# A change to a kernel

A Trainium2 kernel in raw Bass for eight cores. Each change is traced through the code before it is run; then its result is given, and at the end why.

## The inputs

From the reference program:

~~~python
D_MODEL = 1024
BATCH = 8
SEQ = 4096
DEPTH = 1
HEAD_DIM = 64
DIL_GROUPS = ((128, 1), (512, 4), (2048, 16))
DIL_HEADS = 4
DIL_WIDTH = len(DIL_GROUPS) * DIL_HEADS * HEAD_DIM
DIL_OUT = DIL_HEADS * HEAD_DIM
SWA_Q_HEADS = 16
SWA_KV_HEADS = 2
SWA_REP = SWA_Q_HEADS // SWA_KV_HEADS
SWA_WINDOW = 128
SWA_Q_WIDTH = SWA_Q_HEADS * HEAD_DIM
SWA_KV_WIDTH = SWA_KV_HEADS * HEAD_DIM
N_ALIBI_HEADS = SWA_Q_HEADS + len(DIL_GROUPS) * DIL_HEADS
ATTN_BLOCK = 128
SPLIT_SIZES = (DIL_WIDTH, DIL_WIDTH, DIL_WIDTH, SWA_Q_WIDTH, SWA_KV_WIDTH, SWA_KV_WIDTH, D_MODEL, D_MODEL)
SPLIT_POINTS = tuple(sum(SPLIT_SIZES[:i + 1]) for i in range(len(SPLIT_SIZES) - 1))
IN_COLS = sum(SPLIT_SIZES)
N_EXPERTS = 32
TOP_K = 4
D_FF = 1024
SWIGLU_LIMIT = 7.0
SWIGLU_ALPHA = 1.702
MOE_BLOCK = 128
LN_EPS = 1e-5
DEEPNORM_ALPHA = (2 * DEPTH) ** 0.25
DEEPNORM_BETA = (8 * DEPTH) ** -0.25
NEG_INF = -1e30
def setup_inputs(seed: int = 0) -> dict:
    key = jax.random.key(seed)
    ks = jax.random.split(key, 20)
    f32 = jnp.float32
    beta = DEEPNORM_BETA
    col_scale = jnp.concatenate([
        jnp.ones((2 * DIL_WIDTH,), f32), jnp.full((DIL_WIDTH,), beta, f32),
        jnp.ones((SWA_Q_WIDTH + SWA_KV_WIDTH,), f32), jnp.full((SWA_KV_WIDTH,), beta, f32),
        jnp.ones((2 * D_MODEL,), f32)])
    nrm = lambda k, shape: jax.random.normal(k, shape, f32)
    return {
        "x": nrm(ks[0], (BATCH, SEQ, D_MODEL)),
        "w_in": nrm(ks[1], (DEPTH, D_MODEL, IN_COLS)) * (D_MODEL ** -0.5) * col_scale,
        "sinks": 0.5 * nrm(ks[2], (DEPTH, SWA_Q_HEADS)),
        "w_proj_a": nrm(ks[3], (DEPTH, DIL_OUT, D_MODEL)) * (DIL_OUT ** -0.5),
        "w_proj_b": nrm(ks[4], (DEPTH, SWA_Q_WIDTH, D_MODEL)) * (SWA_Q_WIDTH ** -0.5),
        "w_out": nrm(ks[5], (DEPTH, D_MODEL, D_MODEL)) * (D_MODEL ** -0.5) * beta,
        "ln1_g": 1.0 + 0.05 * nrm(ks[6], (DEPTH, D_MODEL)),
        "ln1_b": 0.02 * nrm(ks[7], (DEPTH, D_MODEL)),
        "router_w": nrm(ks[8], (DEPTH, D_MODEL, N_EXPERTS)) * (D_MODEL ** -0.5),
        "router_b": 0.01 * nrm(ks[9], (DEPTH, N_EXPERTS)),
        "w_gate": nrm(ks[10], (DEPTH, N_EXPERTS, D_MODEL, D_FF)) * (D_MODEL ** -0.5),
        "b_gate": 0.02 * nrm(ks[11], (DEPTH, N_EXPERTS, D_FF)),
        "w_up": nrm(ks[12], (DEPTH, N_EXPERTS, D_MODEL, D_FF)) * (D_MODEL ** -0.5),
        "b_up": 0.02 * nrm(ks[13], (DEPTH, N_EXPERTS, D_FF)),
        "w_down": nrm(ks[14], (DEPTH, N_EXPERTS, D_FF, D_MODEL)) * (D_FF ** -0.5) * beta,
        "b_down": 0.02 * nrm(ks[15], (DEPTH, N_EXPERTS, D_MODEL)),
        "ln2_g": 1.0 + 0.05 * nrm(ks[16], (DEPTH, D_MODEL)),
        "ln2_b": 0.02 * nrm(ks[17], (DEPTH, D_MODEL)),
    }
~~~

## The kernel

This version passes the check below. Parts that the changes do not touch are left out, as marked.

~~~python
import numpy as np
from contextlib import ExitStack
import concourse.bass as bass
import concourse.mybir as mybir
from concourse.bass_utils import run_bass_kernel_spmd
F32 = mybir.dt.float32
BF16 = mybir.dt.bfloat16
I32 = mybir.dt.int32
U32 = mybir.dt.uint32
AF = mybir.ActivationFunctionType
ALU = mybir.AluOpType
AX = mybir.AxisListType
S = 4096
D = 1024
NT = S // 128
NCORES = 8
ALPHA = 2.0 ** 0.25
LN_EPS = 1e-5
NEG = -1.0e30
NE = 32
CAP = 640
NB = CAP // 128
SG = CAP // 2
NSLOT = NE * CAP
# ... lines 25 to 28 left out
DIL = [1, 1, 4, 16]
def host_consts():
    ident = np.eye(128, dtype=np.float32)
# ... lines 32 to 34 left out
    for m, (maxd, scale) in enumerate(MASKS):
# ... lines 36 to 45 left out
def acc_count(bu):
    na = 0
# ... lines 48 to 50 left out
class Own:
    def __init__(self, sem):
        self.sem, self.n = sem, 0
    def mark(self, inst):
        inst.then_inc(self.sem, 1)
        self.n += 1
def build():
# ... lines 58 to 60 left out
    ident_d = nc.dram_tensor("ident", [128, 128], F32, kind="ExternalInput").ap()
# ... lines 62 to 66 left out
    wpa_d = nc.dram_tensor("w_proj_a", [256, D], F32, kind="ExternalInput").ap()
    wpb_d = nc.dram_tensor("w_proj_b", [D, D], F32, kind="ExternalInput").ap()
    wo_d = nc.dram_tensor("w_out", [D, D], F32, kind="ExternalInput").ap()
    lnp_d = nc.dram_tensor("lnp", [128, 4 * D], F32, kind="ExternalInput").ap()
    rw_d = nc.dram_tensor("router_w", [D, 32], F32, kind="ExternalInput").ap()
    rb_d = nc.dram_tensor("rb", [128, 32], F32, kind="ExternalInput").ap()
    cst_d = nc.dram_tensor("cst", [128, 320], F32, kind="ExternalInput").ap()
    wgate_d = nc.dram_tensor("w_gate", [32, D, D], F32, kind="ExternalInput").ap()
    wup_d = nc.dram_tensor("w_up", [32, D, D], F32, kind="ExternalInput").ap()
    wdown_d = nc.dram_tensor("w_down", [32, D, D], F32, kind="ExternalInput").ap()
    bgu_d = nc.dram_tensor("bgu", [128, 512], F32, kind="ExternalInput").ap()
# ... lines 78 to 84 stand in the diff
            return st.enter_context(nc.sbuf_tensor("sb_" + name, shape, dt))
        def ps(name, shape, dt, st=es):
            return st.enter_context(nc.psum_tensor("ps_" + name, shape, dt))
        def sem(name):
            return es.enter_context(nc.semaphore(name))
# ... lines 90 to 93 left out
        ident = sb("ident", [128, 128], F32)
        identb = sb("identb", [128, 128], BF16)
# ... lines 96 to 98 left out
        idx_all = sb("idx_all", [128, NT * 4], I32)
        gate_all = sb("gate_all", [128, NT * 4], F32)
        cst = sb("cst", [128, 320], F32)
        utri, ones_f, iota_e, ebase = cst[:, 0:128], cst[:, 128:256], cst[:, 256:288], cst[:, 288:320]
        pX = ExitStack()
        xT = sb("xT", [128, 8, S], BF16, pX)
        v_own = Own(sem("v_own"))
# ... lines 106 to 113 left out
        def sp_0(e):
            e.dma_start(out=ident[:], in_=ident_d).then_inc(d_ident, 16)
# ... lines 116 to 150 left out
        with ExitStack() as p1:
            QT = [sb("QT%d" % i, [128, S], BF16, p1) for i in range(2)]
# ... lines 153 to 177 left out
        def pool_1(e):
# ... lines 179 to 183 left out
            for ji, (g, p) in enumerate(JOBS):
                par = ji % 2
# ... lines 186 to 199 left out
        def pe_1(e):
# ... lines 201 to 227 left out
            for ji, (g, p) in enumerate(JOBS):
                par, r, n0 = ji % 2, DIL[g], first_group(ji)
# ... lines 230 to 279 left out
        def evac_to(n):
# ... lines 281 to 289 left out
            dst = QT[ji % 2] if k < 8 else KTd
# ... lines 291 to 295 left out
        def act_1(e):
            for ji, (g, p) in enumerate(JOBS):
                r = DIL[g]
                nbs = NT // r
                for n in range(0 if ji == 0 else first_group(ji), first_group(ji) + (8 if g == 0 else 24), 2):
                    e.wait_ge(s1_pj, n + 1)
                    dst, src = evac_to(n)
# ... lines 303 to 322 left out
        def dve_1(e):
            for ji, (g, p) in enumerate(JOBS):
# ... lines 325 to 327 left out
                for n in range(1 if ji == 0 else first_group(ji) + 1, first_group(ji) + (8 if g == 0 else 24), 2):
                    e.wait_ge(s1_pj, n + 1)
                    dst, src = evac_to(n)
# ... lines 331 to 333 left out
                for qb in range(NT + 1):
# ... lines 335 to 345 left out
                    if qb >= 1 and (qb - 1) % 2 == 1 and g != 1:
                        bu = (32 * ji + qb - 1) // 2
                        e.wait_ge(s1_pv, 2 * bu + 2)
                        if g == 0:
                            b4, half = (bu % 16) // 2, bu % 2
                            si, hs = b4 % 2, slice(half * 256, half * 256 + 256)
# ... lines 352 to 395 left out
        with ExitStack() as p2:
            wg = sb("wg", [128, 8, 2048], BF16, p2)
# ... lines 398 to 405 left out
            sg = sb("sg", [128, 2048], F32, p2)
# ... lines 407 to 413 left out
            stats = sb("stats", [128, 12], F32, p2)
            mv = sb("mv", [128, 8], F32, p2)
            lg = sb("lg", [128, 32], F32, p2)
            top8 = sb("top8", [128, 8], F32, p2)
            idx8 = sb("idx8", [128, 8], U32, p2)
            idxf = sb("idxf", [128, 8], F32, p2)
            negmax = sb("negmax", [128, 1], F32, p2)
            e4 = sb("e4", [128, 4], F32, p2)
            s4 = sb("s4", [128, 2], F32, p2)
            mask = sb("mask", [128, 32], F32, p2)
# ... lines 424 to 431 stand in the diff
        F, CT, CL = B[0:5], B[5:7], B[7]
        d_c2, d_w2, d_x2 = sem("d_c2"), sem("d_w2"), sem("d_x2")
        d_oT = [sem("d_oT%d" % i) for i in range(2)]
# ... lines 435 to 437 left out
        s2_rt, s2_lg, s2_ps = sem("s2_rt"), sem("s2_lg"), sem("s2_pos")
        s2_sg, s2_mTa, s2_yTa, s2_sq, s2_na, s2_yb, s2_e4 = (sem("s2_" + n) for n in
                                                           ("sg", "mTa", "yTa", "sqrt", "na", "ybf", "e4"))
# ... lines 441 to 447 stand in the diff
                            in_=w_in_v[:, :, C_GA + n4 * 512:C_GA + (n4 + 1) * 512]).then_inc(d_w2, 16)
            e.dma_start(out=wpa[:], in_=wpa_d.rearrange("(c p) d -> p c d", p=128)).then_inc(d_w2, 16)
            for hf in range(2):
                hs = slice(hf * 512, (hf + 1) * 512)
                e.dma_start(out=wpb[:, :, hs], in_=wpb_d.rearrange("(c p) d -> p c d", p=128)[:, :, hs]).then_inc(d_w2, 16)
                e.dma_start(out=wo[:, :, hs], in_=wo_d.rearrange("(c p) d -> p c d", p=128)[:, :, hs]).then_inc(d_w2, 16)
        def sp_2w(e):
            e.dma_start(out=cst[:], in_=cst_d).then_inc(d_c2, 16)
            e.dma_start(out=rw[:], in_=rw_d.rearrange("(dc p) e -> p dc e", p=128)).then_inc(d_c2, 16)
            e.dma_start(out=rb[:], in_=rb_d).then_inc(d_c2, 16)
            e.dma_start(out=ln1[:].rearrange("p a d -> p (a d)"), in_=lnp_d[:, 0:2048]).then_inc(d_c2, 16)
        def weights_2(e):
# ... lines 460 to 466 stand in the diff
                        e.wait_ge(s2_p, 4 * (a - 1))
                    e.dma_start(out=oTt[a % 2][:], in_=oT_d[:, :, ts].rearrange("c p t -> p c t")).then_inc(d_oT[a % 2], 16)
# ... lines 469 to 480 stand in the diff
                    n4 = half * 2 + n2
                    if half == 0 and n2 == 0:
                        if a >= 1:
                            e.wait_ge(s2_mTv, a)
                    elif half == 0:
# ... lines 486 to 489 left out
                    for dc in range(8):
# ... lines 491 to 493 left out
            def proj(a, which):
                nck, w_, c0 = (2, wpa, 8) if which == 0 else (8, wpb, 0)
                for hf in range(2):
# ... lines 497 to 500 left out
                    else:
                        e.wait_ge(s2_m, 4 * a + 1 + hf)
# ... lines 503 to 506 left out
            def tail(a):
                for hf in range(2):
                    e.wait_ge(s2_m1, 2 * a + 1 + hf)
# ... lines 510 to 514 left out
                    for c4 in range(4):
                        c = hf * 4 + c4
                        m = e.transpose(out=F[(4, 0)[hf]][:, c4 * 128:(c4 + 1) * 128], in_=m1[:, c * 128:(c + 1) * 128],
                                        identity=ident[:])
# ... lines 519 to 521 left out
                for hf in range(2):
                    e.wait_ge(s2_m, 4 * a + 3 + hf)
# ... lines 524 to 527 left out
            def router_tr(c):
                e.wait_ge(s2_y, c + 1)
# ... lines 530 to 532 left out
                for hf in range(2):
                    for c4 in range(4):
                        k = hf * 4 + c4
                        m = e.transpose(out=CT[hf][:, c4 * 128:(c4 + 1) * 128], in_=y32s[c % 2][:, k * 128:(k + 1) * 128],
                                        identity=ident[:])
                    m.then_inc(s2_rt, 1)
            def logits(c):
                e.wait_ge(s2_yTa, c + 1)
                e.wait_ge(s2_yTv, c + 1)
                if c >= 1:
                    e.wait_ge(s2_clr, c)
                for dc in range(8):
                    m = e.matmul(out=CL[:, 0:32], lhsT=yT[:, dc, :], rhs=rw[:, dc, :], start=(dc == 0), stop=(dc == 7))
                m.then_inc(s2_lg, 1)
# ... lines 547 to 553 stand in the diff
                if a < NT:
                    gates(a, 0)
                    proj(a, 0)
# ... lines 557 to 561 left out
                    logits(c)
                if a < NT:
                    proj(a, 1)
# ... lines 565 to 570 stand in the diff
                a, b, c = s_, s_ - 1, s_ - 2
                if 0 <= b < NT:
                    e.wait_ge(s2_var, b + 1)
                    e.activation(out=mv[:, 2:3], in_=mv[:, 2:3], func=AF.Sqrt).then_inc(s2_sq, 1)
                if a < NT:
                    for n4 in range(2):
# ... lines 577 to 579 left out
                        e.activation(out=sg[:, n4 * 512:(n4 + 1) * 512], in_=F[n4][:], func=AF.Sigmoid).then_inc(s2_sg, 1)
                if c >= 0:
                    e.wait_ge(s2_rt, 2 * c + 1)
                    e.copy(out=yT[:, 0:4, :], in_=CT[0][:].rearrange("p (c t) -> p c t", c=4)).then_inc(s2_yTa, 1)
                if 0 <= b < NT:
                    e.wait_ge(s2_mv, b + 1)
                    e.wait_ge(s2_m1, 2 * b + 2)
                    e.activation(out=m2[:], in_=zts[b % 2][:], func=AF.Identity, scale=mv[:, 3:4],
                                 bias=mv[:, 4:5]).then_inc(s2_na, 1)
                    e.wait_ge(s2_y, b + 1)
                    if b >= 2:
                        e.wait_ge(d_xs2[b % 2], 64 * (b // 2))
                    e.copy(out=ybf[b % 2][:], in_=y32s[b % 2][:]).then_inc(s2_yb, 1)
                if a < NT:
                    for n4 in range(2, 4):
# ... lines 595 to 597 left out
                        e.activation(out=sg[:, n4 * 512:(n4 + 1) * 512], in_=F[n4 - 2][:], func=AF.Sigmoid).then_inc(s2_sg, 1)
                if c >= 0:
                    e.wait_ge(s2_top, c + 1)
                    e.activation(out=e4[:], in_=top8[:, 0:4], func=AF.Exp, bias=negmax[:, 0:1], scale=1.0,
                                 accum_out=s4[:, 0:1]).then_inc(s2_e4, 1)
# ... lines 603 to 605 left out
        def dve_2(e):
            def own(inst):
                v_own.mark(inst)
                e.wait_ge(v_own.sem, v_own.n)
            def ln_stats(b):
# ... lines 611 to 617 left out
                e.tensor_scalar(out=mv[:, 2:3], in0=mv[:, 1:2], scalar1=LN_EPS, scalar2=None, op0=ALU.add).then_inc(s2_var, 1)
                e.wait_ge(s2_sq, b + 1)
                own(e.reciprocal(out=mv[:, 3:4], in_=mv[:, 2:3]))
                e.scalar_tensor_tensor(out=mv[:, 4:5], in0=mv[:, 0:1], scalar=-1.0, in1=mv[:, 3:4],
                                       op0=ALU.mult, op1=ALU.mult).then_inc(s2_mv, 1)
            def gated(a, which):
                for hf in range(2):
                    hs = slice(hf * 512, (hf + 1) * 512)
                    e.wait_ge(s2_p, 4 * a + 2 * which + hf + 1)
                    e.wait_ge(s2_sg, 4 * a + 2 * which + hf + 1)
                    if which == 0:
                        if a >= 1:
                            e.wait_ge(s2_tr, 2 * a)
                        e.tensor_tensor(out=m1[:, hs], in0=F[2 + hf][:], in1=sg[:, hs], op=ALU.mult).then_inc(s2_m, 1)
                    else:
                        if a >= 1:
                            e.wait_ge(s2_y, a)
                        e.tensor_tensor(out=m2[:, hs], in0=F[2 + hf][:], in1=sg[:, 1024 + hf * 512:1536 + hf * 512],
                                        op=ALU.mult).then_inc(s2_m, 1)
            def choose(c):
                e.wait_ge(s2_lg, c + 1)
                own(e.tensor_tensor(out=lg[:], in0=CL[:, 0:32], in1=rb[:], op=ALU.add))
                own(e.max(out=top8[:], in_=lg[:]))
                own(e.max_index(out=idx8[:], in_max=top8[:], in_values=lg[:]))
                e.tensor_copy(out=idxf[:], in_=idx8[:])
                e.tensor_scalar(out=negmax[:], in0=top8[:, 0:1], scalar1=-1.0, scalar2=None, op0=ALU.mult).then_inc(s2_top, 1)
                e.tensor_scalar(out=mask[:], in0=lg[:], scalar1=top8[:, 3:4], scalar2=None, op0=ALU.is_ge).then_inc(s2_mask, 1)
# ... lines 645 to 665 stand in the diff
                a, b, c = s_, s_ - 1, s_ - 2
                if 0 <= b < NT:
                    ln_stats(b)
# ... lines 669 to 671 left out
                if 0 <= b < NT:
                    e.wait_ge(s2_na, b + 1)
                    e.tensor_tensor(out=m2[:], in0=m2[:], in1=ln1[:, 0, :], op=ALU.mult).then_inc(s2_gam, 1)
# ... lines 675 to 678 left out
                if a < NT:
# ... lines 680 to 683 left out
                    for hf in range(2):
                        hs = slice(hf * 512, (hf + 1) * 512)
                        e.wait_ge(s2_o, 2 * a + hf + 1)
                        if a >= 2:
                            e.wait_ge(s2_na, a - 1)
                        e.scalar_tensor_tensor(out=zts[a % 2][:, hs], in0=xres[:, hs], scalar=float(ALPHA), in1=F[2 + hf][:],
# ... lines 690 to 695 stand in the diff
            e.reg_mov(bc, NSLOT - 1)
            for s_ in range(NT + 2):
                a, b, c = s_, s_ - 1, s_ - 2
                if 0 <= b < NT:
                    e.wait_ge(s2_gam, b + 1)
                    if b >= 2:
                        e.wait_ge(d_y32[b % 2], 16 * (b // 2))
                        e.wait_ge(s2_rt, 2 * (b - 1))
                        e.wait_ge(s2_yb, b - 1)
                    e.tensor_tensor(out=y32s[b % 2][:], in0=m2[:], in1=ln1[:, 1, :], op=ALU.add).then_inc(s2_y, 1)
                if a < NT:
                    for hf in range(2):
                        hs = slice(hf * 512, (hf + 1) * 512)
                        e.wait_ge(s2_m, 4 * a + 3 + hf)
                        e.tensor_tensor(out=m1[:, hs], in0=m1[:, hs], in1=m2[:, hs], op=ALU.add).then_inc(s2_m1, 1)
                if c >= 0:
                    e.wait_ge(s2_idx, c + 1)
                    e.wait_ge(s2_yb, c + 1)
                    for k in range(4):
# ... lines 715 to 734 stand in the diff
            ysb = [sb("ysb%d" % i, [128, D], BF16, p4) for i in range(2)]
            pT = [ps("pT%d" % i, [128, 1024], BF16, p4) for i in range(2)]
# ... lines 737 to 778 stand in the diff
                par = e_ % 2
                e.wait_ge(s3_Te, (e_ + 1) * NB)
                e.wait_ge(d_wg[par], 32 * (e_ // 2 + 1))
                for n in range(16):
                    sgi, fc = n // 8, n % 8
                    ss, q = slice(sgi * SG, (sgi + 1) * SG), e_ * 16 + n
                    if q >= 2:
                        e.wait_ge(s3_gt, q - 1)
                    for dc in range(8):
                        m = e.matmul(out=pG[n % 2][:, 0:SG], lhsT=wgt[par][:, dc, fc * 128:(fc + 1) * 128],
                                     rhs=xsT[par][:, dc, ss], start=(dc == 0), stop=(dc == 7))
                    m.then_inc(s3_G, 1)
                    if n == 0:
                        e.wait_ge(d_wu[par], 32 * (e_ // 2 + 1))
                    if q >= 2:
                        e.wait_ge(s3_ub, q - 1)
                    for dc in range(8):
                        m = e.matmul(out=pU[n % 2][:, 0:SG], lhsT=wup[par][:, dc, fc * 128:(fc + 1) * 128],
                                     rhs=xsT[par][:, dc, ss], start=(dc == 0), stop=(dc == 7))
                    m.then_inc(s3_U, 1)
                if e_ + 1 < NE:
# ... lines 800 to 816 stand in the diff
                    n = e_ * NB + blk
                    e.wait_ge(s3_T, n + 1)
                    if e_ >= 2 and blk == 0:
# ... lines 820 to 857 stand in the diff
                    if n < 16:
                        col = e_ * 8 + n % 8
                        e.wait_ge(s3_G, q + 1)
                        if q >= 2:
# ... lines 862 to 990 stand in the diff
            pe_1(e)
            barrier(e, 2)
            pe_2(e)
# ... lines 994 to 999 stand in the diff
            act_1(e)
            barrier(e, 2)
# ... lines 1002 to 1016 left out
        def gpsimd(e):
            barrier(e, 1)
# ... lines 1019 to 1029 stand in the diff
            sp_1(e)
            barrier(e, 2)
            sp_2w(e)
# ... lines 1033 to 1045 left out
def kernel(**inputs):
# ... lines 1047 to 1051 left out
    ident, negd = host_consts()
# ... lines 1053 to 1059 left out
    bgu = np.concatenate([f("b_gate").reshape(32, 8, 128).transpose(2, 0, 1).reshape(128, 256),
# ... lines 1061 to 1078 left out
~~~

## The check

Each version is built for the chip and then run in the instruction-level simulator with its race detector on. The run must end, and the outputs must be finite and agree with the reference within bounds. A version can fail by a data race, a semaphore race, a deadlock, NaN or inf, wrong values, a read of memory that it has not written, or a refusal by the build. The simulator fills memory that was never written with NaN and refuses most reads of bytes that still belong to an earlier tile. The race detector takes semaphore waits and drains, with what follows from them, as order. Queue order serves between TensorE's matmuls and transposes, except in the row-tile case below; on another engine it does not order a compute instruction's write after an earlier compute instruction's read, whatever the distance. It also counts as data races, when nothing orders them, two engines on one PSUM bank and 32-partition quadrant, reads included; two matmuls from different row tiles of one tiling mode into one bank and quadrant; and two Pool instructions in which different Q7 cores both read or both write the same 16 partitions, the cores being counted from each operand's start partition. A wait on an engine's compute instruction covers its earlier compute instructions. Most reads of SBUF or PSUM bytes last written under another tensor's name are refused, padding included.

## Change 1, to the kernel above

~~~diff
--- before.py
+++ after.py
@@ -78,7 +78,9 @@
     bdn_d = nc.dram_tensor("b_down", [32, D], F32, kind="ExternalInput").ap()
     y32_d = nc.dram_tensor("y32_scratch", [S, D], F32, kind="ExternalOutput").ap()
     xs_d = nc.dram_tensor("xs_scratch", [NSLOT, D], BF16, kind="ExternalOutput").ap()
-    ys_d = nc.dram_tensor("ys_scratch", [NSLOT, D], BF16, kind="ExternalOutput").ap()
+    ys_d = nc.dram_tensor("ys_scratch", [NSLOT + 128, D], BF16, kind="ExternalOutput").ap()
+    gs_d = nc.dram_tensor("gs_scratch", [NSLOT, 1], F32, kind="ExternalOutput").ap()
+    gT_d = nc.dram_tensor("gT_scratch", [32, S], F32, kind="ExternalOutput").ap()
     es = ExitStack()
     with es:
         def sb(name, shape, dt, st=es):
@@ -424,8 +426,10 @@
             slotf = sb("slotf", [128, 32], F32, p2)
             ovf = sb("ovf", [128, 32], F32, p2)
             CNT = sb("CNT", [128, 32], F32, p2)
-            oh = sb("oh", [128, 32], F32, p2)
-            j32 = sb("j32", [128, 32], F32, p2)
+            oh4 = sb("oh4", [128, 4, 32], F32, p2)
+            j4 = sb("j4", [128, 4, 32], F32, p2)
+            gd = sb("gd", [128, 32], F32, p2)
+            gts = [sb("gts%d" % i, [32, 128], F32, p2) for i in range(2)]
             slotk = sb("slotk", [128, 4], F32, p2)
             okk = sb("okk", [128, 4], F32, p2)
             B = [ps("B%d" % i, [128, 512], F32, p2) for i in range(8)]
@@ -441,7 +445,9 @@
         s2_m, s2_mTv, s2_z, s2_var, s2_mv, s2_gam, s2_yTv = (sem("s2_" + n) for n in
                                                             ("m", "mTv", "z", "var", "mv", "gam", "yTv"))
         s2_top, s2_mask, s2_clr, s2_idx = sem("s2_top"), sem("s2_mask"), sem("s2_clr"), sem("s2_idx")
-        s2_m1, s2_y = sem("s2_m1"), sem("s2_y")
+        s2_m1, s2_y, s2_gd = sem("s2_m1"), sem("s2_y"), sem("s2_gd")
+        d_gs2, s2_gts = sem("d_gs2"), sem("s2_gts")
+        d_gts = [sem("d_gts%d" % i) for i in range(2)]
         def pool_2w(e):
             for n4 in range(4):
                 e.dma_start(out=wg[:, :, n4 * 512:(n4 + 1) * 512],
@@ -460,7 +466,10 @@
             e.wait_ge(d_w2, 16 * 9)
             e.wait_ge(d_c2, 16 * 4)
         def sp_2(e):
-            for a in range(NT + 1):
+            for a in range(NT + 4):
+                if a >= 4:
+                    e.wait_ge(s2_gts, a - 3)
+                    e.dma_start(out=gT_d[:, (a - 4) * 128:(a - 3) * 128], in_=gts[a % 2][:]).then_inc(d_gts[a % 2], 16)
                 if a < NT:
                     ts = slice(a * 128, (a + 1) * 128)
                     if a >= 2:
@@ -469,12 +478,13 @@
                     if a >= 1:
                         e.wait_ge(s2_z, 2 * a)
                     e.dma_start(out=xres[:], in_=x[ts, :]).then_inc(d_x2, 16)
-                if a >= 1:
+                if 1 <= a <= NT:
                     b = a - 1
                     e.wait_ge(s2_y, b + 1)
                     e.dma_start(out=y32_d[b * 128:(b + 1) * 128, :], in_=y32s[b % 2][:]).then_inc(d_y32[b % 2], 16)
             for i in range(2):
                 e.wait_ge(d_y32[i], 16 * 16)
+                e.wait_ge(d_gts[i], 16 * 16)
         def pe_2(e):
             def gates(a, half):
                 for n2 in range(2):
@@ -547,7 +557,11 @@
             def pos(c):
                 e.wait_ge(s2_mask, c + 1)
                 e.matmul(out=CL[:, 32:64], lhsT=utri, rhs=mask[:], start=True, stop=True)
-                e.matmul(out=CL[:, 64:96], lhsT=ones_f, rhs=mask[:], start=True, stop=True).then_inc(s2_ps, 1)
+                m = e.matmul(out=CL[:, 64:96], lhsT=ones_f, rhs=mask[:], start=True, stop=True)
+                if c >= 1:
+                    e.wait_ge(s2_gd, c)
+                    m = e.transpose(out=CL[0:32, 96:224], in_=gd[:], identity=ident[:])
+                m.then_inc(s2_ps, 1)
             weights_2(e)
             for s_ in range(NT + 2):
                 a, c = s_, s_ - 2
@@ -565,6 +579,9 @@
                     tail(a)
                 if c >= 0:
                     pos(c)
+            e.wait_ge(s2_clr, NT)
+            e.wait_ge(s2_gd, NT)
+            e.transpose(out=CL[0:32, 96:224], in_=gd[:], identity=ident[:]).then_inc(s2_ps, 1)
         def act_2(e):
             weights_2(e)
             for s_ in range(NT + 2):
@@ -645,21 +662,31 @@
             def place(c):
                 e.wait_ge(s2_ps, c + 1)
                 e.wait_ge(s2_e4, c + 1)
-                own(e.reciprocal(out=s4[:, 1:2], in_=s4[:, 0:1]))
+                e.reciprocal(out=s4[:, 1:2], in_=s4[:, 0:1])
+                if c >= 1:
+                    if c >= 3:
+                        e.wait_ge(d_gts[(c - 1) % 2], 16 * ((c - 1) // 2))
+                    e.tensor_copy(out=gts[(c - 1) % 2][:], in_=CL[0:32, 96:224]).then_inc(s2_gts, 1)
                 own(e.tensor_tensor(out=slotf[:], in0=CL[:, 32:64], in1=CNT[:], op=ALU.add))
                 e.tensor_tensor(out=CNT[:], in0=CL[:, 64:96], in1=CNT[:], op=ALU.add).then_inc(s2_clr, 1)
                 own(e.tensor_scalar(out=ovf[:], in0=slotf[:], scalar1=float(CAP), scalar2=1.0e6,
                                     op0=ALU.is_ge, op1=ALU.mult))
                 own(e.tensor_tensor(out=slotf[:], in0=slotf[:], in1=ebase, op=ALU.add))
                 own(e.tensor_tensor(out=slotf[:], in0=slotf[:], in1=ovf[:], op=ALU.add))
-                for k in range(4):
-                    own(e.tensor_scalar(out=oh[:], in0=iota_e, scalar1=idxf[:, k:k + 1], scalar2=None, op0=ALU.is_equal))
-                    own(e.tensor_tensor(out=j32[:], in0=oh[:], in1=slotf[:], op=ALU.mult))
-                    own(e.reduce_sum(out=slotk[:, k:k + 1], in_=j32[:], axis=AX.X))
-                own(e.tensor_scalar(out=okk[:], in0=slotk[:], scalar1=float(NSLOT), scalar2=None, op0=ALU.is_lt))
+                own(e.tensor_tensor(out=oh4[:], in0=iota_e.unsqueeze(1).to_broadcast([128, 4, 32]),
+                                    in1=idxf[:, 0:4].unsqueeze(2).to_broadcast([128, 4, 32]), op=ALU.is_equal))
+                own(e.tensor_tensor(out=j4[:], in0=oh4[:], in1=slotf[:].unsqueeze(1).to_broadcast([128, 4, 32]), op=ALU.mult))
+                own(e.reduce_sum(out=slotk[:], in_=j4[:], axis=AX.X))
+                e.tensor_scalar(out=okk[:], in0=slotk[:], scalar1=float(NSLOT), scalar2=None, op0=ALU.is_lt)
                 own(e.tensor_scalar(out=e4[:], in0=e4[:], scalar1=s4[:, 1:2], scalar2=None, op0=ALU.mult))
                 own(e.tensor_tensor(out=gate_all[:, c * 4:(c + 1) * 4], in0=e4[:], in1=okk[:], op=ALU.mult))
-                e.tensor_copy(out=idx_all[:, c * 4:(c + 1) * 4], in_=slotk[:]).then_inc(s2_idx, 1)
+                e.tensor_scalar(out=idx_all[:, c * 4:(c + 1) * 4], in0=slotk[:], scalar1=float(NSLOT), scalar2=None,
+                                op0=ALU.min).then_inc(s2_idx, 1)
+                own(e.tensor_tensor(out=j4[:], in0=oh4[:],
+                                    in1=gate_all[:, c * 4:(c + 1) * 4].unsqueeze(2).to_broadcast([128, 4, 32]), op=ALU.mult))
+                if c >= 1:
+                    e.wait_ge(s2_ps, c + 1)
+                e.reduce_sum(out=gd[:], in_=j4[:].rearrange("p k x -> p x k"), axis=AX.X).then_inc(s2_gd, 1)
             own(e.memset(CNT[:], 0.0))
             weights_2(e)
             for s_ in range(NT + 2):
@@ -690,6 +717,9 @@
                                                op0=ALU.mult, op1=ALU.add).then_inc(s2_z, 1)
                 if c >= 0:
                     place(c)
+            e.wait_ge(s2_ps, NT + 1)
+            e.wait_ge(d_gts[1], 16 * (NT // 2 - 1))
+            e.tensor_copy(out=gts[1][:], in_=CL[0:32, 96:224]).then_inc(s2_gts, 1)
         def pool_2(e):
             weights_2(e)
             bc = e.alloc_register("bc")
@@ -715,20 +745,25 @@
                         e.indirect_dma_start(
                             out=xs_d[:, :], out_offset=bass.IndirectOffsetOnAxis(ap=idx_all[:, c * 4 + k:c * 4 + k + 1], axis=0),
                             in_=ybf[c % 2][:, :], in_offset=None, bounds_check=bc, oob_is_err=False).then_inc(d_xs2[c % 2], 16)
+                    for k in range(4):
+                        e.indirect_dma_start(
+                            out=gs_d[:, :], out_offset=bass.IndirectOffsetOnAxis(ap=idx_all[:, c * 4 + k:c * 4 + k + 1], axis=0),
+                            in_=gate_all[:, c * 4 + k:c * 4 + k + 1], in_offset=None, bounds_check=bc,
+                            oob_is_err=False).then_inc(d_gs2, 16)
             for i in range(2):
                 e.wait_ge(d_xs2[i], 64 * 16)
-            return bc
+            e.wait_ge(d_gs2, 64 * NT)
         pX.close()
         with ExitStack() as p4:
             wgt = [sb("wgt%d" % i, [128, 8, D], BF16, p4) for i in range(2)]
             wup = [sb("wup%d" % i, [128, 8, D], BF16, p4) for i in range(2)]
             wdn = [sb("wdn%d" % i, [128, 8, D], BF16, p4) for i in range(2)]
-            bdr = [sb("bdr%d" % i, [1, D], BF16, p4) for i in range(2)]
             bgu = sb("bgu", [128, 512], F32, p4)
-            onesr = sb("onesr", [1, 128], BF16, p4)
-            xs = [sb("xs%d" % i, [128, D], BF16, p4) for i in range(2)]
+            zrow = sb("zrow", [128, D], BF16, p4)
+            xs = [sb("xs%d" % i, [128, NB, D], BF16, p4) for i in range(2)]
+            gsl = [sb("gsl%d" % i, [128, NB], F32, p4) for i in range(2)]
             xsT = [sb("xsT%d" % i, [128, 8, CAP], BF16, p4) for i in range(2)]
-            hT = [sb("hT%d" % i, [128, 8, CAP], BF16, p4) for i in range(2)]
+            hT = sb("hT", [128, 8, CAP], BF16, p4)
             gtt = [sb("gtt%d" % i, [128, SG], F32, p4) for i in range(2)]
             sgm = [sb("sgm%d" % i, [128, SG], F32, p4) for i in range(2)]
             ubt = [sb("ubt%d" % i, [128, SG], F32, p4) for i in range(2)]
@@ -737,42 +772,48 @@
             pG = [ps("pG%d" % i, [128, 512], F32, p4) for i in range(2)]
             pU = [ps("pU%d" % i, [128, 512], F32, p4) for i in range(2)]
             pY = [ps("pY%d" % i, [128, 512], F32, p4) for i in range(2)]
-        d_bgu = sem("d_bgu")
-        d_wg, d_wu, d_wd, d_bd = ([sem("d_%s%d" % (n, i)) for i in range(2)] for n in ("wg", "wu", "wd", "bd"))
+        d_bgu, d_zrow = sem("d_bgu"), sem("d_zrow")
+        d_wg, d_wu, d_wd = ([sem("d_%s%d" % (n, i)) for i in range(2)] for n in ("wg", "wu", "wd"))
         d_xs = [sem("d_xs%d" % i) for i in range(2)]
+        d_gsl = [sem("d_gsl%d" % i) for i in range(2)]
         d_ys = [sem("d_ys%d" % i) for i in range(2)]
         s3_T, s3_Te, s3_G, s3_U, s3_Y = sem("s3_T"), sem("s3_Te"), sem("s3_G"), sem("s3_U"), sem("s3_Y")
-        s3_gt, s3_sg, s3_ub, s3_cl, s3_gs, s3_h = (sem("s3_" + n) for n in ("gt", "sg", "ub", "cl", "gs", "h"))
-        s3_ya, s3_yv = sem("s3_ya"), sem("s3_yv")
+        s3_gt, s3_sg, s3_ub, s3_gs, s3_h = (sem("s3_" + n) for n in ("gt", "sg", "ub", "gs", "h"))
+        s3_ya, s3_zr = sem("s3_ya"), sem("s3_zr")
         def sp_3(e):
             e.dma_start(out=bgu[:], in_=bgu_d).then_inc(d_bgu, 16)
             def rows_in(e_):
-                for blk in range(NB):
-                    n = e_ * NB + blk
-                    if n >= 2:
-                        e.wait_ge(s3_T, n - 1)
-                    e.dma_start(out=xs[n % 2][:], in_=xs_d[n * 128:(n + 1) * 128, :]).then_inc(d_xs[n % 2], 16)
+                r0 = e_ * CAP
+                if e_ >= 2:
+                    e.wait_ge(s3_T, (e_ - 1) * NB)
+                e.dma_start(out=xs[e_ % 2][:], in_=xs_d[r0:r0 + CAP, :].rearrange("(n p) d -> p n d", p=128)).then_inc(d_xs[e_ % 2], 16)
+                if e_ >= 2:
+                    e.wait_ge(s3_ya, 2 * (e_ - 1) * NB)
+                e.dma_start(out=gsl[e_ % 2][:], in_=gs_d[r0:r0 + CAP, :].rearrange("(n p) o -> p (n o)", p=128),
+                            allow_slow_non_contiguous=True).then_inc(d_gsl[e_ % 2], 16)
             rows_in(0)
+            e.wait_ge(s3_zr, 1)
+            e.dma_start(out=ys_d[NSLOT:NSLOT + 128, :], in_=zrow[:]).then_inc(d_zrow, 16)
             for e_ in range(NE):
                 if e_ + 1 < NE:
                     rows_in(e_ + 1)
                 for blk in range(NB):
                     n = e_ * NB + blk
-                    e.wait_ge(s3_ya, n + 1)
-                    e.wait_ge(s3_yv, n + 1)
+                    e.wait_ge(s3_ya, 2 * n + 2)
                     e.dma_start(out=ys_d[n * 128:(n + 1) * 128, :], in_=ysb[n % 2][:]).then_inc(d_ys[n % 2], 16)
             for i in range(2):
                 e.wait_ge(d_ys[i], 16 * (NE * NB // 2))
+            e.wait_ge(d_zrow, 16)
         def pe_3(e):
             def turn(e_):
+                e.wait_ge(d_xs[e_ % 2], 16 * (e_ // 2 + 1))
                 for blk in range(NB):
                     n = e_ * NB + blk
-                    e.wait_ge(d_xs[n % 2], 16 * (n // 2 + 1))
                     if n >= 2:
                         e.wait_ge(s3_Te, n - 1)
                     for dc in range(8):
-                        m = e.transpose(out=pT[n % 2][:, dc * 128:(dc + 1) * 128], in_=xs[n % 2][:, dc * 128:(dc + 1) * 128],
-                                        identity=identb[:])
+                        m = e.transpose(out=pT[n % 2][:, dc * 128:(dc + 1) * 128],
+                                        in_=xs[e_ % 2][:, blk, dc * 128:(dc + 1) * 128], identity=identb[:])
                     m.then_inc(s3_T, 1)
             turn(0)
             for e_ in range(NE):
@@ -800,17 +841,15 @@
                     turn(e_ + 1)
                 e.wait_ge(s3_h, (e_ + 1) * 16)
                 e.wait_ge(d_wd[par], 32 * (e_ // 2 + 1))
-                e.wait_ge(d_bd[par], 16 * (e_ // 2 + 1))
                 for blk in range(NB):
                     n = e_ * NB + blk
                     for hf in range(2):
                         if n >= 1:
-                            e.wait_ge(s3_ya if hf == 0 else s3_yv, n)
+                            e.wait_ge(s3_ya, 2 * n - 1 + hf)
                         for fc in range(8):
-                            e.matmul(out=pY[hf][:], lhsT=hT[par][:, fc, blk * 128:(blk + 1) * 128],
-                                     rhs=wdn[par][:, fc, hf * 512:(hf + 1) * 512], start=(fc == 0), stop=False)
-                        e.matmul(out=pY[hf][:], lhsT=onesr[0:1, :], rhs=bdr[par][0:1, hf * 512:(hf + 1) * 512],
-                                 start=False, stop=True).then_inc(s3_Y, 1)
+                            m = e.matmul(out=pY[hf][:], lhsT=hT[:, fc, blk * 128:(blk + 1) * 128],
+                                         rhs=wdn[par][:, fc, hf * 512:(hf + 1) * 512], start=(fc == 0), stop=(fc == 7))
+                        m.then_inc(s3_Y, 1)
         def act_3(e):
             def turned(e_):
                 for blk in range(NB):
@@ -820,38 +859,39 @@
                         e.wait_ge(s3_U, (e_ - 1) * 16)
                     e.copy(out=xsT[e_ % 2][:, :, blk * 128:(blk + 1) * 128],
                            in_=pT[n % 2][:].rearrange("p (c t) -> p c t", c=8)).then_inc(s3_Te, 1)
-            e.wait_ge(d_bgu, 16)
             turned(0)
             for e_ in range(NE):
                 for n in range(16):
-                    q, col = e_ * 16 + n, e_ * 8 + n % 8
+                    q = e_ * 16 + n
                     e.wait_ge(s3_gt, q + 1)
                     if q >= 2:
                         e.wait_ge(s3_gs, q - 1)
                     e.activation(out=sgm[n % 2][:], in_=gtt[n % 2][:], func=AF.Sigmoid, scale=1.702).then_inc(s3_sg, 1)
-                    e.wait_ge(s3_U, q + 1)
-                    if q >= 2:
-                        e.wait_ge(s3_h, q - 1)
-                    e.activation(out=ubt[n % 2][:], in_=pU[n % 2][:, 0:SG], func=AF.Identity,
-                                 bias=bgu[:, 256 + col:256 + col + 1], scale=1.0).then_inc(s3_ub, 1)
                 if e_ + 1 < NE:
                     turned(e_ + 1)
+                e.wait_ge(d_gsl[e_ % 2], 16 * (e_ // 2 + 1))
                 for blk in range(NB):
                     n = e_ * NB + blk
-                    e.wait_ge(s3_Y, 2 * n + 1)
                     if n >= 2:
                         e.wait_ge(d_ys[n % 2], 16 * (n // 2))
-                    e.copy(out=ysb[n % 2][:, 0:512], in_=pY[0][:]).then_inc(s3_ya, 1)
+                    for hf in range(2):
+                        e.wait_ge(s3_Y, 2 * n + 1 + hf)
+                        e.activation(out=ysb[n % 2][:, hf * 512:(hf + 1) * 512], in_=pY[hf][:], func=AF.Copy,
+                                     scale=gsl[e_ % 2][:, blk:blk + 1]).then_inc(s3_ya, 1)
         def dve_3(e):
-            v_own.mark(e.memset(onesr[:], 1.0))
-            e.wait_ge(d_bgu, 16)
             def product(q):
                 n = q % 16
                 sgi, fc = n // 8, n % 8
-                e.wait_ge(s3_cl, q + 1)
                 e.wait_ge(s3_gs, q + 1)
-                e.scalar_tensor_tensor(out=hT[q // 16 % 2][:, fc, sgi * SG:(sgi + 1) * SG], in0=ubt[q % 2][:], scalar=1.0,
-                                       in1=gtt[q % 2][:], op0=ALU.add, op1=ALU.mult).then_inc(s3_h, 1)
+                e.wait_ge(s3_ub, q + 1)
+                if q >= 16 and n == 0:
+                    e.wait_ge(s3_Y, (q // 16) * NB * 2)
+                e.scalar_tensor_tensor(out=hT[:, fc, sgi * SG:(sgi + 1) * SG], in0=ubt[q % 2][:], scalar=-6.0,
+                                       in1=gtt[q % 2][:], op0=ALU.max, op1=ALU.mult).then_inc(s3_h, 1)
+            e.memset(zrow[:], 0.0).then_inc(s3_zr, 1)
+            e.wait_ge(d_bgu, 16)
+            v_own.mark(e.tensor_scalar(out=bgu[:, 256:512], in0=bgu[:, 256:512], scalar1=1.0, scalar2=None, op0=ALU.add))
+            e.wait_ge(v_own.sem, v_own.n)
             for e_ in range(NE):
                 for n in range(17):
                     q = e_ * 16 + n
@@ -862,129 +902,125 @@
                             e.wait_ge(s3_h, q - 1)
                         e.tensor_scalar(out=gtt[n % 2][:], in0=pG[n % 2][:, 0:SG], scalar1=bgu[:, col:col + 1], scalar2=7.0,
                                         op0=ALU.add, op1=ALU.min).then_inc(s3_gt, 1)
+                        e.wait_ge(s3_U, q + 1)
+                        e.tensor_scalar(out=ubt[n % 2][:], in0=pU[n % 2][:, 0:SG], scalar1=bgu[:, 256 + col:257 + col],
+                                        scalar2=8.0, op0=ALU.add, op1=ALU.min).then_inc(s3_ub, 1)
                     if n >= 1:
                         product(q - 1)
-                for blk in range(NB):
-                    n = e_ * NB + blk
-                    e.wait_ge(s3_Y, 2 * n + 2)
-                    if n >= 2:
-                        e.wait_ge(d_ys[n % 2], 16 * (n // 2))
-                    e.tensor_copy(out=ysb[n % 2][:, 512:1024], in_=pY[1][:]).then_inc(s3_yv, 1)
         def pool_3(e):
-            def load_expert(e_):
-                par = e_ % 2
-                if e_ >= 2:
-                    e.wait_ge(s3_Y, (e_ - 1) * NB * 2)
-                for dst, src, d in ((wgt, wgate_d, d_wg), (wup, wup_d, d_wu), (wdn, wdown_d, d_wd)):
-                    for hf in range(2):
-                        hs = slice(hf * 512, (hf + 1) * 512)
-                        e.dma_start(out=dst[par][:, :, hs],
-                                    in_=src[e_].rearrange("(dc p) f -> p dc f", p=128)[:, :, hs]).then_inc(d[par], 16)
-                e.dma_start(out=bdr[par][:], in_=bdn_d[e_:e_ + 1, :]).then_inc(d_bd[par], 16)
-            load_expert(0)
+            def load(e_, dst, src, d):
+                for hf in range(2):
+                    e.dma_start(out=dst[e_ % 2][:, hf * 4:(hf + 1) * 4, :],
+                                in_=src[e_].rearrange("(dc p) f -> p dc f", p=128)[:, hf * 4:(hf + 1) * 4, :]).then_inc(d[e_ % 2], 16)
+            for e_ in range(2):
+                load(e_, wgt, wgate_d, d_wg)
+                load(e_, wup, wup_d, d_wu)
+                load(e_, wdn, wdown_d, d_wd)
             for e_ in range(NE):
-                if e_ + 1 < NE:
-                    load_expert(e_ + 1)
                 for n in range(16):
                     q = e_ * 16 + n
-                    e.wait_ge(s3_ub, q + 1)
-                    e.tensor_scalar(out=ubt[n % 2][:], in0=ubt[n % 2][:], scalar1=7.0, scalar2=-7.0,
-                                    op0=ALU.min, op1=ALU.max).then_inc(s3_cl, 1)
                     e.wait_ge(s3_sg, q + 1)
                     e.tensor_tensor(out=gtt[n % 2][:], in0=gtt[n % 2][:], in1=sgm[n % 2][:], op=ALU.mult).then_inc(s3_gs, 1)
+                    if n == 2 and 1 <= e_ < NE - 1:
+                        e.wait_ge(s3_Y, e_ * NB * 2)
+                        load(e_ + 1, wdn, wdown_d, d_wd)
+                if e_ + 2 < NE:
+                    e.wait_ge(s3_U, (e_ + 1) * 16)
+                    load(e_ + 2, wgt, wgate_d, d_wg)
+                    load(e_ + 2, wup, wup_d, d_wu)
         with ExitStack() as p5:
             ln2 = sb("ln2", [128, 2, 1024], F32, p5)
-            G = [[sb("G%d_%d" % (k, i), [128, D], BF16, p5) for i in range(2)] for k in range(4)]
-            yr = [sb("yr%d" % i, [128, D], F32, p5) for i in range(2)]
-            acc = sb("acc5", [128, D], F32, p5)
-            z2 = sb("z2", [128, D], F32, p5)
+            bdn = sb("bdn", [32, D], F32, p5)
+            gT = sb("gT", [32, S], F32, p5)
+            G = [sb("G%d" % i, [128, 4, D], BF16, p5) for i in range(3)]
+            yr = [sb("yr%d" % i, [128, D], F32, p5) for i in range(3)]
+            z2 = [sb("z2_%d" % i, [128, D], F32, p5) for i in range(2)]
             tn = sb("tn", [128, D], F32, p5)
             ot = [sb("ot%d" % i, [128, D], F32, p5) for i in range(2)]
             stats2 = sb("stats2", [128, 12], F32, p5)
-            mv2 = sb("mv2", [128, 8], F32, p5)
-        d_ln2 = sem("d_ln2")
-        d_yr = [sem("d_yr%d" % i) for i in range(2)]
-        d_G = [[sem("d_G%d_%d" % (k, i)) for i in range(2)] for k in range(4)]
+            mv2 = [sb("mv2_%d" % i, [128, 4], F32, p5) for i in range(2)]
+            pZ = [ps("pZ%d" % i, [128, 1024], F32, p5) for i in range(2)]
+        d_ln2, d_bdn = sem("d_ln2"), sem("d_bdn")
+        d_yr = [sem("d_yr%d" % i) for i in range(3)]
+        d_G = [sem("d_G%d" % i) for i in range(3)]
         d_out = [sem("d_out%d" % i) for i in range(2)]
-        s4_zero, s4_acc, s4_z, s4_var, s4_sq, s4_mv, s4_na, s4_gam, s4_o = (
-            sem("s4_" + n) for n in ("zero", "acc", "z", "var", "sqrt", "mv", "na", "gam", "o"))
+        s4_sum, s4_z, s4_var, s4_sq, s4_o = (sem("s4_" + n) for n in ("sum", "z", "var", "sqrt", "o"))
         def sp_4(e):
             e.dma_start(out=ln2[:].rearrange("p a d -> p (a d)"), in_=lnp_d[:, 2048:4096]).then_inc(d_ln2, 16)
-            for i in range(NT + 1):
+            e.dma_start(out=bdn[:], in_=bdn_d).then_inc(d_bdn, 16)
+            e.dma_start(out=gT[:], in_=gT_d).then_inc(d_bdn, 16)
+            for i in range(NT + 2):
                 if i < NT:
-                    if i >= 2:
-                        e.wait_ge(s4_z, i - 1)
-                    e.dma_start(out=yr[i % 2][:], in_=y32_d[i * 128:(i + 1) * 128, :]).then_inc(d_yr[i % 2], 16)
-                if i >= 1:
-                    j = i - 1
+                    if i >= 3:
+                        e.wait_ge(s4_z, i - 2)
+                    e.dma_start(out=yr[i % 3][:], in_=y32_d[i * 128:(i + 1) * 128, :]).then_inc(d_yr[i % 3], 16)
+                if i >= 2:
+                    j = i - 2
                     e.wait_ge(s4_o, j + 1)
                     e.dma_start(out=out[j * 128:(j + 1) * 128, :], in_=ot[j % 2][:]).then_inc(d_out[j % 2], 16)
             for i in range(2):
                 e.wait_ge(d_out[i], 16 * 16)
-        def pool_4(e, bc):
-            for k in range(4):
-                for i in range(2):
-                    m = e.memset(G[k][i][:], 0.0)
-            m.then_inc(s4_zero, 1)
-            e.wait_ge(s4_zero, 1)
-            e.wait_ge(d_ln2, 16)
-            for i in range(NT + 1):
-                if i < NT:
-                    if i >= 2:
-                        e.wait_ge(s4_acc, i - 1)
+        def pool_4(e):
+            bz = e.alloc_register("bz")
+            e.reg_mov(bz, NSLOT)
+            for i in range(NT):
+                if i >= 3:
+                    e.wait_ge(s4_sum, i - 2)
+                for k in range(4):
+                    e.indirect_dma_start(
+                        out=G[i % 3][:, k, :], out_offset=None, in_=ys_d[:, :],
+                        in_offset=bass.IndirectOffsetOnAxis(ap=idx_all[:, i * 4 + k:i * 4 + k + 1], axis=0),
+                        bounds_check=bz, oob_is_err=False).then_inc(d_G[i % 3], 16)
+        def pe_4(e):
+            e.wait_ge(d_bdn, 32)
+            for i in range(NT):
+                if i >= 2:
+                    e.wait_ge(s4_z, i - 1)
+                for hf in range(2):
+                    e.matmul(out=pZ[i % 2][:, hf * 512:(hf + 1) * 512], lhsT=gT[:, i * 128:(i + 1) * 128],
+                             rhs=bdn[:, hf * 512:(hf + 1) * 512], start=True, stop=False)
+                    if hf == 0:
+                        e.wait_ge(d_G[i % 3], 64 * (i // 3 + 1))
                     for k in range(4):
-                        e.indirect_dma_start(
-                            out=G[k][i % 2][:, :], out_offset=None, in_=ys_d[:, :],
-                            in_offset=bass.IndirectOffsetOnAxis(ap=idx_all[:, i * 4 + k:i * 4 + k + 1], axis=0),
-                            bounds_check=bc, oob_is_err=False).then_inc(d_G[k][i % 2], 16)
-                if i >= 1:
-                    j = i - 1
-                    e.wait_ge(s4_gam, j + 1)
-                    if j >= 2:
-                        e.wait_ge(d_out[j % 2], 16 * (j // 2))
-                    e.tensor_tensor(out=ot[j % 2][:], in0=tn[:], in1=ln2[:, 1, :], op=ALU.add).then_inc(s4_o, 1)
+                        m = e.matmul(out=pZ[i % 2][:, hf * 512:(hf + 1) * 512], lhsT=identb[:],
+                                     rhs=G[i % 3][:, k, hf * 512:(hf + 1) * 512], start=False, stop=(k == 3))
+                m.then_inc(s4_sum, 1)
         def dve_4(e):
             def own(inst):
                 v_own.mark(inst)
                 e.wait_ge(v_own.sem, v_own.n)
+            def finish(i):
+                mv = mv2[i % 2]
+                e.wait_ge(s4_sq, i + 1)
+                if i >= 1:
+                    e.wait_ge(s4_o, i)
+                e.reciprocal(out=mv[:, 2:3], in_=mv[:, 3:4])
+                own(e.scalar_tensor_tensor(out=tn[:], in0=z2[i % 2][:], scalar=mv[:, 0:1], in1=ln2[:, 0, :],
+                                           op0=ALU.subtract, op1=ALU.mult))
+                if i >= 2:
+                    e.wait_ge(d_out[i % 2], 16 * (i // 2))
+                e.scalar_tensor_tensor(out=ot[i % 2][:], in0=tn[:], scalar=mv[:, 2:3], in1=ln2[:, 1, :],
+                                       op0=ALU.mult, op1=ALU.add).then_inc(s4_o, 1)
             e.wait_ge(d_ln2, 16)
             for i in range(NT):
-                for k in range(4):
-                    e.wait_ge(d_G[k][i % 2], 16 * (i // 2 + 1))
-                    g = gate_all[:, i * 4 + k:i * 4 + k + 1]
-                    if k == 0:
-                        own(e.tensor_scalar(out=acc[:], in0=G[0][i % 2][:], scalar1=g, scalar2=None, op0=ALU.mult))
-                    elif k < 3:
-                        own(e.scalar_tensor_tensor(out=acc[:], in0=G[k][i % 2][:], scalar=g, in1=acc[:],
-                                                   op0=ALU.mult, op1=ALU.add))
-                    else:
-                        e.scalar_tensor_tensor(out=acc[:], in0=G[k][i % 2][:], scalar=g, in1=acc[:],
-                                               op0=ALU.mult, op1=ALU.add).then_inc(s4_acc, 1)
-                e.wait_ge(s4_acc, i + 1)
-                e.wait_ge(d_yr[i % 2], 16 * (i // 2 + 1))
-                if i >= 1:
-                    e.wait_ge(s4_na, i)
-                e.scalar_tensor_tensor(out=z2[:], in0=yr[i % 2][:], scalar=float(ALPHA), in1=acc[:],
+                mv = mv2[i % 2]
+                e.wait_ge(s4_sum, i + 1)
+                e.wait_ge(d_yr[i % 3], 16 * (i // 3 + 1))
+                e.scalar_tensor_tensor(out=z2[i % 2][:], in0=yr[i % 3][:], scalar=float(ALPHA), in1=pZ[i % 2][:],
                                        op0=ALU.mult, op1=ALU.add).then_inc(s4_z, 1)
                 e.wait_ge(s4_z, i + 1)
-                e.bn_stats(out=stats2[:, 0:6], in_=z2[:, 0:512])
-                own(e.bn_stats(out=stats2[:, 6:12], in_=z2[:, 512:1024]))
-                own(e.bn_aggr(out=mv2[:, 0:2], in_=stats2[:, 0:12]))
-                e.tensor_scalar(out=mv2[:, 2:3], in0=mv2[:, 1:2], scalar1=LN_EPS, scalar2=None, op0=ALU.add).then_inc(s4_var, 1)
-                e.wait_ge(s4_sq, i + 1)
-                own(e.reciprocal(out=mv2[:, 3:4], in_=mv2[:, 2:3]))
-                e.scalar_tensor_tensor(out=mv2[:, 4:5], in0=mv2[:, 0:1], scalar=-1.0, in1=mv2[:, 3:4],
-                                       op0=ALU.mult, op1=ALU.mult).then_inc(s4_mv, 1)
-                e.wait_ge(s4_na, i + 1)
-                e.tensor_tensor(out=tn[:], in0=tn[:], in1=ln2[:, 0, :], op=ALU.mult).then_inc(s4_gam, 1)
+                e.bn_stats(out=stats2[:, 0:6], in_=z2[i % 2][:, 0:512])
+                own(e.bn_stats(out=stats2[:, 6:12], in_=z2[i % 2][:, 512:1024]))
+                own(e.bn_aggr(out=mv[:, 0:2], in_=stats2[:, 0:12]))
+                e.tensor_scalar(out=mv[:, 2:3], in0=mv[:, 1:2], scalar1=LN_EPS, scalar2=None, op0=ALU.add).then_inc(s4_var, 1)
+                if i >= 1:
+                    finish(i - 1)
+            finish(NT - 1)
         def act_4(e):
             for i in range(NT):
+                mv = mv2[i % 2]
                 e.wait_ge(s4_var, i + 1)
-                e.activation(out=mv2[:, 2:3], in_=mv2[:, 2:3], func=AF.Sqrt).then_inc(s4_sq, 1)
-                e.wait_ge(s4_mv, i + 1)
-                if i >= 1:
-                    e.wait_ge(s4_o, i)
-                e.activation(out=tn[:], in_=z2[:], func=AF.Identity, scale=mv2[:, 3:4], bias=mv2[:, 4:5]).then_inc(s4_na, 1)
+                e.activation(out=mv[:, 3:4], in_=mv[:, 2:3], func=AF.Sqrt).then_inc(s4_sq, 1)
         def tensor(e):
             pe_0(e)
             barrier(e, 1)
@@ -994,6 +1030,7 @@
             barrier(e, 3)
             pe_3(e)
             barrier(e, 4)
+            pe_4(e)
         def scalar(e):
             act_0(e)
             barrier(e, 1)
@@ -1019,11 +1056,11 @@
             pool_1(e)
             barrier(e, 2)
             pool_2w(e)
-            bc = pool_2(e)
+            pool_2(e)
             barrier(e, 3)
             pool_3(e)
             barrier(e, 4)
-            pool_4(e, bc)
+            pool_4(e)
         def sync(e):
             sp_0(e)
             barrier(e, 1)
~~~

### Trace

1. The diff in order, without judgement.
 - DRAM: `ys_d` gains 128 rows; `gs_d` [NSLOT,1] and `gT_d` [32,S] are new.
 - Phase 2 SBUF: `oh4`, `j4`, `gd`, `gts`; semaphores `s2_gd`, `s2_gts`, `d_gts`, `d_gs2`.
 - `sp_2` runs to NT+4 and stores `gts`. `pos` adds a transpose into `CL[0:32, 96:224]`, with one more after the loop.
 - `place` is vectorised, clamps the index to NSLOT and builds dense gates `gd`. `pool_2` scatters gates.
 - Phase 3: `xs` holds a whole expert, `hT` is single, the up bias moves to DVE, ACT scales by `gsl`, weights load in pieces.
 - Phase 4: PE sums `G` and the down bias in `pZ`; DVE normalises one tile late.

2. Space. Phase 2 swaps 256 B for 512+512+128+1024 B, small growth. Phase 3: weights 96 KiB, `xs` 20, `xsT` 20, `hT` 10, gtt/sgm/ubt 7.5, `ysb` 4, `bgu` and `zrow` 4, about 162 KiB against roughly 208 usable. Its PSUM tiles are 2+2+2+2 banks. Phase 4 has about 84 KiB and four banks.

3. Does the transpose meet a DVE access in bank `CL`? `pos(c)` waits `s2_mask`, after `choose` has read columns 0:32. `place(c)` reads after `s2_ps >= c+1`. `logits(c+1)` waits `s2_clr >= c+1`, and that increment follows the `gts` copy and the owned `slotf` read. The last transpose waits `s2_clr, NT`. PE and DVE alternate on the bank. The transpose clears `has_written` bits, but no group is open then, and `logits` starts with `start`.

4. `gd`. `pos(1)` waits `s2_gd >= 1`, from `place(0)`. `place(1)` rewrites `gd` after `s2_ps >= 2`, which that transpose raises. `pos(31)` transposes tile 30, and the tail tile 31 after `s2_gd, NT`; the count reaches NT+1, as DVE awaits. No cycle: each wait names an earlier step.

5. `gts`. At c=1 tile 0 goes to slot 0. At c=3 tile 2 waits `d_gts[0] >= 16`. SP at a=4 waits `s2_gts >= 1`; at a=35 it waits 32 and stores tile 31 from slot 1. The tail copy waits 16*15 for tile 29. Can SP block DVE? SP at a waits the copy from `place(a-3)`, made in DVE step a-1, whose loads were issued at a-1 or earlier. It cannot.

6. DVE hazards in `place`. `reciprocal` lost its own mark, but the owned `slotf` op follows before `s4[:, 1:2]` is read. `okk` is covered by the owned `e4`. The second `j4` write follows the owned `reduce_sum`; the last read of `j4` is covered by the next `place`'s owned ops. `gate_all` is owned before `s2_idx`, so the gate scatter reads finished data. The broadcast inputs are SBUF with step 0 dims, all starting in quadrant 0.

7. Indices. An overflowing slot is above 1e6 and becomes 20480. The scatters have bound NSLOT-1, so they skip it. The gather bound is NSLOT, and row 20480 is in `ys_d`, zeroed from `zrow` after `s3_zr`; SP waits `d_zrow` before barrier 4. So each `G` row is written. All gate scatters finish through `d_gs2 >= 64 * NT`.

8. Suspicion: `gs_d` rows of unfilled slots have no printed writer, yet `gsl` loads all 640 of them. `xs_d` has the same printed shape, a scratch `ExternalOutput` scattered to and then read whole. Whether an omitted line fills `xs_d`, or outputs arrive initialised, is not printed. The scale acts per output partition, so an odd value stays in a `ys_d` row that no index names. The initial-content question remains open.

9. Phase 3 loads. `rows_in(2)` waits `s3_T >= 5`, turn 0 done, and `s3_ya >= 10`, expert 0 evacuated. PE waits `d_xs` once per expert. `wgt`/`wup` for e+2 wait `s3_U >= (e+1)*16`; U follows G on PE. `wdn` for e+1 waits `s3_Y >= e*10`. The last is e=30 loading 31. Two DMAs per tile match the 32 counts.

10. Single `hT`. Product 16 waits `s3_Y >= 10`, expert 0's down matmuls. Those need `s3_h >= 16`, and product 15 ran in trip n=16. ACT evacuates expert 0 before expert 1's sigmoids. No cycle appears. `gtt` and `ubt` share the `s3_h >= q-1` guard for q-2. `pU` is guarded by `s3_ub`, `pG` by `s3_gt`.

11. `pY`: at n=1, hf 0 needs ya >= 1 and hf 1 needs 2, matching the two increments per block. `ysb` waits the store of n-2. The up arithmetic holds: min(x+b+1, 8), then max -6, equals the clamp to ±7 plus one. The bias add is owned before use. ACT no longer reads `bgu`, so its removed wait is unneeded. `Copy` takes a per-partition scale; the Trainium skill says scales may be pointers, with Copy having its own operand handling that it does not detail.

12. Phase 4 PE. `pZ[i%2]` waits z of i-2. `G[i%3]` is refilled after `s4_sum >= i-2`, and PE waits 64*(i//3+1). The K=32 fp32 matmul opens each group and four bf16 identity matmuls follow. Rows 0-31 lie inside the 128-row tile, so these are not disjoint row tiles of one mode; the old K=1 bias matmul mixed with K=128 likewise. Both halves have their own bank. `gT` and `bdn` are complete at 32, and `gT_d` was fenced by SP's `d_gts` waits.

13. Phase 4 DVE. `finish(i-1)` runs in trip i. `z2[i%2]` was last read by the owned op of `finish(i-2)`. `mv` from two tiles back is covered by the `s4_z` wait. ACT reads column 2 before `s4_sq`, and `reciprocal` overwrites it afterwards. `tn` waits `s4_o`. `ot` waits `d_out`, whose store SP issued two tiles earlier. `yr` has three slots, with `s4_z >= i-2`. No loop of waits forms.

14. Forecast: a pass. The riskiest access is `gsl` from `gs_d`; filled slots close through `d_gs2`, while unfilled ones rest on unprinted initial contents, as `xs_d` does in the printed lines. A refusal over the `Copy` operand or the small strided load ranks next; no certain fault was found.

Verdict before the run: it passes the check (chance of passing: 77 in 100).

### Result

The version passed the check. It also gave the right result on a Trainium2 chip.

## Why change 1 passed

A near version failed with a data race:

~~~text
RaceCondition: Single-core race (core 0)
READ(sb_ubt0) without proper synchronization with prior op WRITE(sb_ubt0) which is DVE instruction #2779, but this READ is only synchronized with DVE instructions through #2778.
Prior Instruction I-41117 : DVE TensorScalarPtr out=[dt.float32@sb_ubt0_set:[[320, 128], [1, 320]]] in=[dt.float32@ps_pU0_set:[[512, 128], [1, 320]], dt.float32@sb_bgu_set+256:[[512, 128], [1, 1]], 8] op0=AluOpType.add reverse0=False op1=AluOpType.min reverse1=False apply_transpose=False is_tensor_scalar_addr=False is_scalar_tensor_tensor=False is_tensor_tensor_scan=False negate_second_output=False  update:S[s3_ub]++1
[cut]
~~~

From that version to this one:

~~~diff
--- before.py
+++ after.py
@@ -884,4 +884,5 @@
                 sgi, fc = n // 8, n % 8
                 e.wait_ge(s3_gs, q + 1)
+                e.wait_ge(s3_ub, q + 1)
                 if q >= 16 and n == 0:
                     e.wait_ge(s3_Y, (q // 16) * NB * 2)
@@ -992,4 +993,6 @@
                 mv = mv2[i % 2]
                 e.wait_ge(s4_sq, i + 1)
+                if i >= 1:
+                    e.wait_ge(s4_o, i)
                 e.reciprocal(out=mv[:, 2:3], in_=mv[:, 3:4])
                 own(e.scalar_tensor_tensor(out=tn[:], in0=z2[i % 2][:], scalar=mv[:, 0:1], in1=ln2[:, 0, :],
~~~

The easiest place to break is `product(q)`, which reads `ubt[q % 2]` just written by the same engine. DVE now issues `gtt(q)`, then `ubt(q)`, then in the next trip (for q below 15 of an expert) `gtt(q+1)` and `ubt(q+1)`, and only then the product.

Its wait `e.wait_ge(s3_gs, q + 1)` leads back through Pool, `s3_sg` and ACT to `s3_gt`, which the `gtt(q)` instruction raises. That covers DVE through `gtt(q)` and stops one instruction short of `ubt(q)`. The PE chain adds nothing: the U matmul of q+1 waits at most `s3_ub >= q`. Inside an expert another wait does close the gap: `gtt(q+1)` waits `s3_h >= q`, which `product(q-1)` raises, and DVE issues that product after `ubt(q)`. This fails for the first product of an expert, where `product(q-1)` is absent or precedes `ubt(q)`, and for the last, which no `gtt(q+1)` precedes. Those two products of each expert are the ones left open.

The near version lacked `e.wait_ge(s3_ub, q + 1)` there. Its message fits: the unordered write is DVE #2779, carrying `update:S[s3_ub]++1`, while the read of `sb_ubt0` is synchronised through #2778, by position the `gtt` write. Its operands, `ps_pU0` and `sb_bgu_set+256`, fit the first product of expert 0. The rule comes from the message and the check's text: order on DVE needs a wait or an explicit drain. The Trainium skill agrees that a same-engine read-after-write needs a semaphore, though it measured stale data only without an intervening op.

The other added line, `e.wait_ge(s4_o, i)`, matters at the end: `finish(31)` follows `finish(30)` directly and rewrites `tn`. A failure without it is not run.

The trace in hindsight. The forecast was right. The recounted semaphore totals, banks and bytes hold. Step 10 covers this region but closes only buffer reuse, `s3_h >= q-1`, and the PSUM guards; it never tests whether `product` sees the finished `ubt(q)`, so `s3_ub` in `product` goes unquoted. Step 13 does name the second guard, "`tn` waits `s4_o`", without the tail trip that needs it. Step 14 calls `gsl` the riskiest access. The pass settles step 8's doubt only so far: the simulator accepted the reads of `gs_d`, and who fills the unfilled rows is still unprinted. Step 11's per-partition scale on `Copy` and step 12's mix of K=32 and K=128 in one bank are accepted by build and simulator; the chip run also came out right.

To carry over. When work moves onto the engine that later consumes it, check which exact instruction each remaining wait reaches: a chain through other engines may cover only the instruction before the producer, and then a wait on the producer's own semaphore or on a later compute instruction of its engine, or an explicit drain, is needed.
